# A change to a kernel

A Trainium2 kernel in raw Bass. Each change is traced through the code before it is run; then its result is given, and at the end why.

## The inputs

From the reference program:

~~~python
D_MODEL = 1024
BATCH = 1
SEQ = 256
DEPTH = 1
GRID_W = 64
CTX_LEN = 256
N_BRANCH = 3
BRANCH_WIDTH = D_MODEL // 2
POOL_WINDOWS = (2, 4, 8, 16)
POOL_GROUPS = len(POOL_WINDOWS)
POOL_GROUP_DIM = BRANCH_WIDTH // POOL_GROUPS
DIFF_HEAD_DIM = 64
DIFF_HEADS = BRANCH_WIDTH // (2 * DIFF_HEAD_DIM)
DIFF_V_DIM = 2 * DIFF_HEAD_DIM
DIFF_QK_WIDTH = DIFF_HEADS * 2 * DIFF_HEAD_DIM
DIFF_V_WIDTH = DIFF_HEADS * DIFF_V_DIM
ROPE_AXIS_FREQS = DIFF_HEAD_DIM // 4
ROPE_THETA = 10000.0
Q_BLOCK = 128
RWKV_HEAD = 64
RWKV_HEADS = BRANCH_WIDTH // RWKV_HEAD
RWKV_WIDTH = RWKV_HEADS * RWKV_HEAD
DECAY_LORA = 64
AAA_LORA = 64
GATE_LORA = 128
RWKV_SPLITS = (RWKV_WIDTH, RWKV_WIDTH, RWKV_WIDTH, 2 * DECAY_LORA, 2 * AAA_LORA, GATE_LORA)
RWKV_IN = 3 * RWKV_WIDTH + 2 * DECAY_LORA + 2 * AAA_LORA + GATE_LORA
IN_SPLITS = (BRANCH_WIDTH, DIFF_QK_WIDTH, DIFF_QK_WIDTH, DIFF_V_WIDTH, RWKV_IN, N_BRANCH * D_MODEL)
N_GROUPS = 4
EXPERTS_PER_GROUP = 8
TOP_K = 2
N_MOD = 6
def setup_inputs(seed=0):
    out = dict(first_inputs(seed))
    for name, value in second_inputs(seed + 1).items():
        if name != "x":
            out[name + "_2"] = value
    return out
def setup_inputs(seed=0):
    import zlib
    import numpy as np
    out = dict(_drawn_inputs(seed))
    spreads = {}
    factors = {'norm1_g': 2.801,
     'pool_scale': 2.903,
     'q_norm_g': 6.383,
     'k_norm_g': 5.819,
     'lambda_qk': 8.0,
     'subln_g': 4.424,
     'decay_w2': 4.473,
     'aaa_a2': 3.102,
     'k_k': 3.183,
     'gn_w': 6.814,
     'gn_b': 7.977,
     'mla_q_norm_2': 8.0,
     'mla_kv_norm_2': 8.0,
     'na_rel_bias_2': 28.394,
     'swa_sinks_2': 56.404}
    for name, (base, spread) in spreads.items():
        noise = np.random.default_rng([zlib.crc32(name.encode()), seed]).standard_normal(out[name].shape)
        drawn = base * np.exp(spread * noise) if base else spread * noise
        out[name] = jnp.asarray(drawn.astype(out[name].dtype))
    for name, factor in factors.items():
        out[name] = (out[name] * factor).astype(out[name].dtype)
    return out
~~~

## The kernel

This version passes the check below. Parts that the changes do not touch are left out, as marked.

~~~python
import math
from contextlib import ExitStack
import numpy as np
import concourse.bass as bass
from concourse import mybir
F32 = mybir.dt.float32
U32 = mybir.dt.uint32
I32 = mybir.dt.int32
ALU = mybir.AluOpType
ACT = mybir.ActivationFunctionType
AX = mybir.AxisListType.X
P = 128
D = 1024
KD = D // P
SEQ = 256
CTX = 256
T = CTX + SEQ
LAT = slice(CTX, T)
# ... lines 19 to 21 left out
BW = 512
JT = BW // P
CH = 64
NCH = T // CH
NE, NG, EPG = 32, 4, 8
SLOTS = 64
# ... lines 28 to 34 left out
NEG = -1e30
TILE = 2048
UPT = TILE // P
# ... lines 38 to 73 left out
        before = a < b if d == 0 else a > b
        upto = a <= b if d == 0 else a >= b
        after = a > b if d == 0 else a < b
# ... lines 77 to 88 left out
        lo = np.clip(np.arange(SEQ) - w // 2, 0, SEQ - 1)
        hi = np.clip(np.arange(SEQ) + w // 2 - 1, 0, SEQ - 1)
# ... lines 91 to 94 left out
    out, at = {}, 0
# ... lines 96 to 109 left out
SW1_AT, SW1_W = offsets([("pool_w", 512), ("w2", 512), ("a2", 512), ("g2", 512), ("router", KD * 36)])
SW2_AT, SW2_W = offsets([("q_up", 2 * 768), ("uk", 512), ("uv", 512)])
SW_W = max(SW1_W, SW2_W)
# ... lines 113 to 115 left out
N_MERGE = KD * 3 * (KD + JT)
N_OUT = KD * KD
N_EVEN = 12 * KD + 32
FH = FT // 2
DOWN = [range(lo, min(lo + 4, FH)) for lo in range(0, FH, 4)]
N_FFN = FT * 2 * KD + KD // 2 * len(DOWN) * UPT
N_ODD = 10 * KD
# ... lines 123 to 128 stand in the diff
ARENA = 25344
EXTRA = ARENA - (BODY - RING) * TILE
class Side:
    def __init__(self, nc, eng, name, full, back, chain, reads, named):
        self.nc, self.eng, self.name = nc, eng, name
        self.full, self.back, self.chain = full, back, chain
# ... lines 135 to 142 left out
    def take(self):
        bank, n = self.reads[self.n_read]
        self.n_read += 1
        self.eng.wait_ge(self.full, self.at("full", n))
        return bank
    def gives(self, ins):
        ins.then_inc(self.back, 1)
        self.n_back += 1
        self.eng.wait_ge(self.back, self.at("back_" + self.name, self.n_back))
    def given(self, ins):
        ins.then_inc(self.back, 1)
        self.n_back += 1
    def does(self, ins):
        ins.then_inc(self.chain, 1)
        self.n_chain += 1
        self.eng.wait_ge(self.chain, self.at("chain_" + self.name, self.n_chain))
    def signals(self, ins, name):
        sem = self.named(name)
        ins.then_inc(sem, 1)
        self.own[name] = self.own.get(name, 0) + 1
        self.eng.wait_ge(sem, self.at(name, self.own[name]))
def build(nc, dram, out):
    with ExitStack() as ctx:
# ... lines 166 to 168 left out
        def S(name):
            if name not in sems:
                sems[name] = ctx.enter_context(nc.semaphore(name))
            return sems[name]
# ... lines 173 to 177 left out
        sw = sb("sw", SW_W)
        mod1 = sb("mod1", 96)
        mod2a = sb("mod2a", 96)
        mod2b = sb("mod2b", 96)
# ... lines 182 to 195 left out
        banks = [ctx.enter_context(nc.psum_tensor(f"bank{i}", [P, 512], F32)) for i in range(8)]
        H = Ht[:, :].rearrange("p (k t) -> p k t", k=KD)
        A = At[:, :].rearrange("p (k t) -> p k t", k=KD)
# ... lines 199 to 201 left out
        def Q(name, i=0, n=1):
            o, w = PARAM_AT[name]
            return par[:, o + i:o + i + n]
        def region(base, cols, pattern=None, **kw):
            v = arena[:, base:base + cols]
            return v.rearrange(pattern, **kw) if pattern else v
# ... lines 208 to 210 left out
        ident, ones, blk = C("ident"), C("ones"), C("blk")
# ... lines 212 to 214 left out
        back = {n: S(f"{n}_gave_back") for n in ("act", "dve")}
# ... lines 216 to 227 left out
        tile_free = []
# ... lines 229 to 235 stand in the diff
        v_in = region(4096, 2048, "p (i n) -> p i n", i=4)
        att_out = H[:, 0:4, 0:CTX]
        pool_out = H[:, 4:8, 0:CTX]
# ... lines 239 to 255 left out
        g_out = A[:, 0:4, 0:CTX]
        SC = {}
        for d, spans in enumerate((((15360, 2048), (19456, 1280)), ((20736, 2048), (22784, 2560)))):
# ... lines 259 to 267 left out
            SC[d]["state"] = sw[:, 1024 + 256 * d:1280 + 256 * d].rearrange("p (j n) -> p j n", j=4)
# ... lines 269 to 277 stand in the diff
        logit = region(4096, 72, "p (i n) -> p i n", i=2)
# ... lines 279 to 328 left out
        def ktvt(d):
# ... lines 330 to 341 stand in the diff
                        nm=small[:, MX + 8 * (u % 4):MX + 8 * (u % 4) + 2],
# ... lines 343 to 345 left out
        def pair(u, base, qk, nk, pv, to, bias=None, sink=None, comb=False, need=()):
# ... lines 347 to 356 left out
        def even_pairs():
            out = []
            heads = lambda vv, hp: [lambda x, h=h: vv[:, x, h * 64:(h + 1) * 64] for h in (2 * hp, 2 * hp + 1)]
            for hp in range(4):
                for i in range(4):
                    nk, qs = T if i >= 2 else CTX, slice(i * P, (i + 1) * P)
                    out.append(pair(len(out), ATT2, [(qf[0:96, h, qs], kf[0:96, h, 0:nk]) for h in (2 * hp, 2 * hp + 1)],
                                    nk, heads(mv, hp), osb[:, hp, qs]))
            for hp in range(4):
                for i in range(4):
                    nk, qs = T if i >= 2 else CTX, slice(i * P, (i + 1) * P)
                    bias = [(CTX, nab[:, h, (i - 2) * SEQ:(i - 1) * SEQ]) for h in (2 * hp, 2 * hp + 1)] if i >= 2 else None
                    out.append(pair(len(out), ATT2, [(naq[r, hp, qs], nak[r, hp, 0:nk]) for r in HALF],
                                    nk, heads(nav, hp), osb[:, 4 + hp, qs], bias=bias,
                                    need=(("bias_in", 16),) if i >= 2 else ()))
            return out
# ... lines 373 to 384 left out
        def barrier(side, name, k):
            me = side if isinstance(side, str) else side.name
            eng = {"pe": nc.tensor, "act": nc.scalar, "dve": nc.vector}[me]
            if me != "pe":
                if side.n_back:
                    eng.wait_ge(side.back, side.n_back)
                if side.n_chain:
                    eng.wait_ge(side.chain, side.n_chain)
            eng.nop().then_inc(S(f"{me}_at_phase"), 1)
            for other in ("pe", "act", "dve"):
                if other != me:
                    eng.wait_ge(S(f"{other}_at_phase"), k)
        @block.tensor
        def _(pe):
# ... lines 399 to 407 left out
            def job(reader, own=False):
                b = 7 if own else st["rr"] % st["banks"]
                st["rr"] += not own
                if last_user[b] is not None:
                    who, n = last_user[b]
                    pe.wait_ge(st["back"][who], at("back_" + who, n))
                return b, reader
            def done(j, last):
                b, reader = j
                last.then_inc(st["full"], 1)
                st["n"] += 1
                gave[reader] += 1
                last_user[b] = (reader, gave[reader])
                reads[reader].append((banks[b], st["n"]))
# ... lines 422 to 425 left out
            def unit(n=1):
                u = st["unit"]
                t, o = divmod(u, UPT)
                assert o + n <= UPT
                if o == 0:
                    pe.wait_ge(st["ring"][t % len(st["ring"])], at("tile", 16 * (t // len(st["ring"]) + 1)))
                st["unit"] += n
                if o + n == UPT:
                    st["free"].append(st["n"] + 1)
                if st["loop"] is not None:
                    return slots_x[t][:, o * P:(o + n) * P]
                s = t % RING
                return ring[:, s * TILE + o * P:s * TILE + (o + n) * P]
            def mm(o, l, r, start, stop, **kw):
                return nc.tensor.matmul(o, l, r, start=start, stop=stop, **kw)
            def phase(k):
                if st["n"]:
                    pe.wait_ge(full, st["n"])
                barrier("pe", "", k)
            def modulation_out():
                pe.wait_ge(back["act"], st["rows"])
                j = job("dve")
# ... lines 448 to 466 stand in the diff
                else:
                    done(st["mod"], last)
                    st["rows"] = gave["act"]
# ... lines 470 to 582 left out
            def out_proj(src, n, name):
                marks[name] = dict(gave)
                for m in range(KD):
                    j = job("dve")
                    for k in range(KD):
                        last = mm(banks[j[0]][:, 0:n], unit(), src(k), k == 0, k == KD - 1)
                    done(j, last)
# ... lines 590 to 668 left out
            def first_slab(k):
                if k in (1, 3, 5, 6, 7):
# ... lines 671 to 680 stand in the diff
            project(4, LAT, "act", "n1")
            project(4, LAT, "act")
# ... lines 683 to 685 left out
            for g in range(4):
                pe.wait_ge(S("pool_diff"), g + 1)
# ... lines 688 to 693 stand in the diff
# ... lines 694 to 701 left out
            for x in range(8):
# ... lines 703 to 705 left out
# ... lines 706 to 713 stand in the diff
# ... lines 714 to 716 left out
                if x >= 4:
# ... lines 718 to 721 left out
# ... lines 722 to 734 stand in the diff
                marks["diffnorm"][h] = dict(gave)
# ... lines 736 to 743 left out
            for part, (wname, src) in enumerate((("w2", u_w), ("a2", u_a))):
                for jt in range(4):
# ... lines 746 to 751 left out
                    second_slab(AT_LORA + 4 * part + jt)
            for jt in range(4):
# ... lines 754 to 761 stand in the diff
# ... lines 762 to 765 left out
            for step in range(NCH):
# ... lines 767 to 862 left out
                for d in range(2):
# ... lines 864 to 875 left out
                    if step < NCH - 1:
                        j = job("dve")
                        b = banks[j[0]][:, 0:256].rearrange("p (j n) -> p j n", j=4)
                        for jt in range(4):
                            for hh in range(2):
                                h = slice(64 * hh, 64 * hh + 64)
# ... lines 882 to 887 stand in the diff
# ... lines 888 to 892 left out
            for jt in range(4):
# ... lines 894 to 914 stand in the diff
                    j = job("act")
# ... lines 916 to 923 stand in the diff
# ... lines 924 to 1053 left out
            marks["proj2"] = dict(gave)
# ... lines 1055 to 1061 stand in the diff
            j = job("act")
# ... lines 1063 to 1090 left out
            for i in range(4):
# ... lines 1092 to 1100 stand in the diff
            norm("n5", A, slice(0, T))
            marks["proj3"] = dict(gave)
# ... lines 1103 to 1113 left out
            for x in range(9):
                src = okk[:, LAT] if x == 8 else oq[:, x, :]
                j = job("dve")
# ... lines 1117 to 1123 stand in the diff
            norm("n6", sq_b, LAT)
# ... lines 1125 to 1137 left out
        def _(act):
# ... lines 1139 to 1189 left out
            def attention(name, pairs, between=lambda u: None):
                n = len(pairs)
                for u in range(n + 2):
                    if u < n:
                        it = pairs[u]
                        for x in range(2):
                            act.wait_ge(S("max_" + name), 2 * u + x + 1)
                            if x == 0 and it["sink"] is not None:
                                f(it["aux"], it["aux"], ACT.Exp)
                            b = a.take()
                            a.given(f(it["p"][x][:, 0:it["nk"]], b[:, 0:it["nk"]], ACT.Exp, bias=it["nm"][:, x:x + 1],
                                      accum_out=it["den"][:, x:x + 1]))
                    if 0 <= u - 2 < n:
                        it = pairs[u - 2]
                        for x in range(len(it["pv"])):
                            b = a.take()
                            a.given(f(it["t"][x][:, 0:it["nk"]], b[:, 0:it["nk"]], ACT.Copy))
                    between(u)
# ... lines 1208 to 1211 left out
            def modulation(x):
                if x % KD == KD - 1:
                    b = a.take()
                    a.given(f(rs_t[:, :], b[:, :], ACT.Copy))
# ... lines 1216 to 1221 left out
            act.dma_start(con[:, 2 * P:CONST_W], dram["con"][:, 2 * P:CONST_W]).then_inc(S("tables_in"), 16)
            act.dma_start(sw[:, 0:SW1_W], dram["sw1"]).then_inc(S("small_in"), 16)
# ... lines 1224 to 1231 left out
            for x in range(8):
# ... lines 1233 to 1237 left out
                a.signals(f(qk_sq[:, x % 2, 0:n], src, ACT.Square), "qk_sq")
# ... lines 1239 to 1245 stand in the diff
                        act.wait_ge(S("kk_unit"), jt - 1)
# ... lines 1247 to 1256 stand in the diff
            for h in range(4):
# ... lines 1258 to 1264 left out
            for part, (dst, bias) in enumerate(((LW, "w0"), (AG, "a0"))):
                for jt in range(4):
                    for x in (jt, 4 + jt):
                        if part == 1 and x in (4, 5):
                            act.wait_ge(S("heads_normed"), 2 * (x - 3))
                        b = a.take()
                        a.given(f(dst[:, x, :], b[:, :], ACT.Sigmoid, bias=Q(bias, x)))
                    second_slab(AT_LORA + 4 * part + jt)
# ... lines 1273 to 1289 stand in the diff
                    b = a.take()
                    a.given(f(ktvt(d), b[:, :], ACT.Copy))
                for level in range(4):
                    for d in range(2):
                        b = a.take()[:, :].rearrange("p (j n) -> p j n", j=4)
                        lo = 0 if level < 3 else 64
# ... lines 1296 to 1299 left out
                for key in ("X", "Uu"):
# ... lines 1301 to 1316 stand in the diff
                b = a.take()
                a.given(f(H[:, 2 * k2:2 * k2 + 2, 0:CTX], b[:, :].rearrange("p (k t) -> p k t", k=2), ACT.Copy))
            f(small[:, LM + 6:LM + 7], eps_c[:, 0:1], ACT.Exp)
            for half in range(2):
# ... lines 1321 to 1323 left out
                if half == 0:
# ... lines 1325 to 1328 left out
                    ins.then_inc(S("group_exp"), 1)
            act.wait_ge(S("top_two"), 1)
            f(r8[:, 174:176], r8[:, 172:174], ACT.Exp).then_inc(S("top_exp"), 1)
            act.dma_start(sw[:, 0:SW2_W], dram["sw2"]).then_inc(S("small_in"), 16)
# ... lines 1333 to 1355 left out
            modulate("n3", slice(0, T), mod2a[:, 0:16])
# ... lines 1357 to 1363 stand in the diff
                a.signals(f(osb[:, 4 + x, :], src, ACT.Square), "mla_sq")
            for x in range(2):
                b = a.take()
                a.gives(f(osb[:, 4 + 3 * x, :] if x else rs_t[:, :], b[:, :], ACT.Sqrt, bias=eps_c[:, 0:1],
                          scale=1.0 / (256 if x == 0 else 128)))
# ... lines 1369 to 1373 left out
                a.given(f(kf[0:64, h, :], b[0:64, :], ACT.Copy))
# ... lines 1375 to 1383 stand in the diff
                q = n // 2
# ... lines 1385 to 1393 left out
            act.dma_start(swa_c, dram["swa"]).then_inc(S("band_in"), 16)
            modulate("n5", slice(0, T), mod2b[:, 0:16])
# ... lines 1396 to 1402 stand in the diff
            ffn(SEQ, "f1")
# ... lines 1404 to 1413 left out
        def _(dve):
            v = dve_s
            V = nc.vector
            tt, ts, stt = V.tensor_tensor, V.tensor_scalar, V.scalar_tensor_tensor
            ADD, SUB, MUL, MAX, EQ = ALU.add, ALU.subtract, ALU.mult, ALU.max, ALU.is_equal
# ... lines 1419 to 1422 left out
# ... lines 1423 to 1433 stand in the diff
# ... lines 1434 to 1446 left out
                if late:
# ... lines 1448 to 1454 stand in the diff
                    return
                for k in range(KD + 1):
                    if k < KD:
                        ins = tt(A[:, k, cols], H[:, k, cols], spread[:, 0:n], MUL)
                        if k < KD - 1:
                            ins.then_inc(S("scaled_" + name), 1)
# ... lines 1461 to 1516 left out
            def rotate(dst, cos, sin, tmp, name=None, rows=slice(0, P)):
# ... lines 1518 to 1522 left out
# ... lines 1523 to 1528 stand in the diff
                v.does(V.memset(pads[x], 0.0))
            for g, w in enumerate(POOL_WINDOWS):
                dve.wait_ge(back["act"], marks["proj1"]["act"] + g + 1)
                v.does(V.tensor_copy(pads[0][:, 16:272], pool_in[:, g, :]))
                src, half, lo, hi = pads[0], 1, 1, 287
# ... lines 1534 to 1585 left out
            for x in range(8):
# ... lines 1587 to 1591 left out
# ... lines 1592 to 1599 stand in the diff
                rotate(lat, C("cos64"), C("sin64"), pads[2][:, 0:SEQ], "rotated")
                if x >= 5:
# ... lines 1602 to 1622 stand in the diff
                dve.wait_ge(back["act"], marks["diffnorm"][h]["act"] + 1)
# ... lines 1624 to 1630 stand in the diff
                r = RKs[:, jt, :]
                v.does(tt(r, AG[:, jt, LAT], AG[:, 4 + jt, LAT], ADD))
                v.does(ts(r, r, Q("k_a", jt), oneka[:, jt:jt + 1], MUL, ADD))
# ... lines 1634 to 1641 stand in the diff
# ... lines 1642 to 1644 left out
                if d == 0:
                    ins = tt(e4, cumt, lw, SUB)
                else:
                    v.does(tt(l3, tots[:, x, :].unsqueeze(2).broadcast_to((P, NCH, CH)), c3, SUB))
                    ins = tt(cumt, e4, lw, ADD)
# ... lines 1650 to 1658 left out
                tt(ARL[:, x, :, 64:128], e1[:, LAT].rearrange("p (c n) -> p c n", c=4),
# ... lines 1660 to 1668 stand in the diff
# ... lines 1669 to 1712 left out
            v.does(ts(mean, mean, 1.0 / 64, None, MUL))
# ... lines 1714 to 1722 stand in the diff
                    jt = 2 * half + x
                    ins = ts(rwo[:, jt, :], b[:, x, :], Q("gn_w", jt), Q("gn_b", jt), MUL, ADD)
                v.gives(ins)
            for jt in range(4):
# ... lines 1727 to 1746 stand in the diff
# ... lines 1747 to 1879 left out
            for k2 in range(4):
                b = v.take()[:, :].rearrange("p (k t) -> p k t", k=2)
                for x in range(2):
                    k = 2 * k2 + x
                    c = 16 * 5 + 2 * k
                    ins = stt(out=H[:, k, LAT], in0=b[:, x, :], scalar=mod1[:, c:c + 1], in1=H[:, k, LAT],
# ... lines 1886 to 1888 left out
            norm("n3", slice(0, T), mod2a, 1)
# ... lines 1890 to 1896 stand in the diff
# ... lines 1897 to 1909 left out
# ... lines 1910 to 1918 stand in the diff
# ... lines 1919 to 2017 left out
# ... lines 2018 to 2024 stand in the diff
# ... lines 2025 to 2029 left out
        def _(sp):
# ... lines 2031 to 2035 left out
            def straight(lo, hi):
                for t in range(lo, hi):
                    if t >= RING:
                        sp.wait_ge(full, tile_free[t - RING])
                    load(t, w[t + NE * EXP_TILES if t >= PRE else t])
# ... lines 2041 to 2050 stand in the diff
            for t in range(PRE - RING, PRE):
                sp.wait_ge(full, tile_free[t])
                first_round(t % RING)
            def again(i, before, tile):
                sp.wait_ge(full_x, before * PER["n"] + (free_x[i] - PER["n"]))
                sp.dma_start(slots_x[i], w[bass.ds(tile, 1)].rearrange("a p n -> (a p) n")).then_inc(ring_x[i], 16)
# ... lines 2057 to 2059 left out
            sp.wait_ge(S("listed"), 1)
            n_spare = sp.value_load(spare_at, min_val=1, max_val=SPARE)
            sp.wait_ge(S("spare_listed"), 1)
            with nc.sync.Fori(0, n_spare) as it:
                expert = sp.value_load(item_expert[0:1, bass.ds(it, 1)], min_val=0, max_val=NE - 1)
                for i in range(BODY):
                    if i % 2 == 0:
                        again(i, it + FIRST, expert * EXP_TILES + (PRE + i // 2))
                    else:
                        sp.wait_ge(full_x, (it + FIRST) * PER["n"] + (free_x[i] - PER["n"]))
                        sp.nop().then_inc(ring_x[i], 16)
            n_rounds = rounds(sp)
            sp.wait_ge(full_x, n_rounds * PER["n"] + free_x[RING - 1] - PER["n"])
            straight(PRE, N_TILES)
def pack(inputs):
    g = {k: np.asarray(v) for k, v in inputs.items()}
    def units(w):
        k, m = w.shape
        return w.reshape(k // P, P, m // P, P).transpose(2, 0, 1, 3).reshape(-1, P, P)
    def wide(w):
        k, n = w.shape
        return w.reshape(k // P, P, n // P, P).transpose(0, 2, 1, 3).reshape(-1, P, P)
    def slabs(w):
        k, m = w.shape
# ... lines 2084 to 2100 stand in the diff
    def ffn(l):
# ... lines 2102 to 2147 left out
    xin2 = g["ctx_2"][0].reshape(2, P, D).transpose(1, 0, 2).reshape(P, 2 * D)
# ... lines 2149 to 2153 left out
    bias = g["na_rel_bias_2"][0][:, kr_ - qr_ + 7, np.clip(kc - qc + 15, 0, 30)]
    bias = np.where(seen[None], bias, np.float32(NEG))
# ... lines 2156 to 2161 left out
    dram = {n: nc.dram_tensor("in_" + n, a.shape, F32, kind="ExternalInput").ap() for n, a in arrays.items()}
# ... lines 2163 to 2172 left out
~~~

## The check

Each version is built for the chip and then run in the instruction-level simulator with its race detector on. The run must end, and the outputs must be finite and agree with the reference within bounds. A version can fail by a data race, a semaphore race, a deadlock, NaN or inf, wrong values, a read of memory that it has not written, or a refusal by the build. The simulator fills memory that was never written with NaN and refuses most reads of bytes that still belong to an earlier tile.

## Change 1, to the kernel above

~~~diff
--- before.py
+++ after.py
@@ -123,6 +123,20 @@
 PRE = (3 * N_ADA + N_QKVP + N_RW + N_MERGE + N_OUT) // UPT
 POST = (N_EVEN + N_OUT + N_FFN + N_ODD + N_OUT + N_FFN) // UPT
 ADA = N_ADA // UPT
+MODS = 3 * ADA
+IN_ROUND = 3
+WITH_DIFF, WITH_NORM, WITH_LORA = (0, 2, 2, 2, 2, 2, 2, 2, 2, 1, 1), (1, 1, 1, 1), (1, 1, 1, 0, 1, 1, 1, 0)
+STEPS = WITH_DIFF + WITH_NORM + WITH_LORA
+AT_NORM, AT_LORA = len(WITH_DIFF), len(WITH_DIFF) + len(WITH_NORM)
+AT_STEPS = KD + 8 * IN_ROUND
+def round_tiles(x):
+    return range(KD + IN_ROUND * x, KD + IN_ROUND * (x + 1))
+def step_tiles(i):
+    return range(AT_STEPS + sum(STEPS[:i]), AT_STEPS + sum(STEPS[:i + 1]))
+EARLY = 6
+LEFT = range(AT_STEPS + sum(STEPS), MODS)
+TAKEN = (1, 2, 3, 5, 6, 8, 9, 10, 12)
+BEHIND = [("pairs", range(0, 2)), ("mods", LEFT[:-KD]), ("pairs", range(2, 4)), ("mods", LEFT[-KD:]), ("pairs", range(4, 6))]
 N_TILES = PRE + POST
 for _n in (N_ADA, N_QKVP, N_RW, N_MERGE, N_OUT, N_EVEN, N_FFN, N_ODD):
     assert _n % UPT == 0
@@ -229,7 +243,11 @@
         act_s = Side(nc, nc.scalar, "act", full, back["act"], chain["act"], reads["act"], S)
         dve_s = Side(nc, nc.vector, "dve", full, back["dve"], chain["dve"], reads["dve"], S)
         cond1 = region(22784, KD * 32, "p (k n) -> p k n", k=KD)
-        cond2 = A[:, 4, 0:CTX].rearrange("p (k n) -> p k n", k=KD)
+        c2t, C2 = sw[:, SW1_W:SW_W], 27
+        merged = [A[:, k, 0:CTX] for k in (5, 6, 7, 4)] + [sw[:, 1536 + 256 * i:1792 + 256 * i] for i in range(2)] + [
+            region(1536 + 256 * i, 256) for i in range(2)]
+        gate_s = region(20480, 256)
+        xtok2 = region(10496, 2048)
         pool_in = region(0, 1024, "p (j t) -> p j t", j=JT)
         q_in = region(1024, 1024, "p (j t) -> p j t", j=JT)
         k_in = region(2048, 2048, "p (j t) -> p j t", j=JT)
@@ -269,9 +287,18 @@
         ysum = sw[:, 0:1024].rearrange("p (c j n) -> p c j n", c=4, j=4)
         rk_t = u_r
         rwo = region(8192, 1024, "p (j t) -> p j t", j=4)
+        def gate_at(m, n):
+            if n == 0:
+                return merged[m]
+            return gate_s if n == 1 and m < EARLY else sig[:, (m - EARLY if n == 1 else m + KD - EARLY) % 6, :]
+        def gates_before(m, n):
+            if n == 0:
+                return 0
+            if n == 1:
+                return m if m < EARLY else 0
+            return max(0, m + KD - 5) if m + KD - EARLY >= 6 else 0
         ysq = region(9216, 1024, "p (x n) -> p x n", x=16)
         sig = region(0, 6 * 256, "p (x t) -> p x t", x=6)
-        merged = region(1536, 2048, "p (k t) -> p k t", k=KD)
         sq_m = region(4096, KD * SEQ, "p (k t) -> p k t", k=KD)
         tok2 = region(0, 2048, "p (i n) -> p i n", i=2)
         yacc = region(2048, 2048, "p (i n) -> p i n", i=2)
@@ -330,12 +357,6 @@
             o = 19456 if d == 0 else 22784
             return region(o + 256, 512)
         marks = {}
-        SECOND = 2 * ADA
-        with_diff, with_norm, with_lora = (0, 2, 2, 2, 2, 2, 2, 2, 2, 1, 1), (1, 1, 1, 1), (1, 1, 1, 0, 1, 1, 1, 0)
-        steps = with_diff + with_norm + with_lora
-        AT_NORM, AT_LORA = len(with_diff), len(with_diff) + len(with_norm)
-        def tiles_of(i):
-            return range(sum(steps[:i]), sum(steps[:i + 1]))
         def work(u, base):
             at = lambda o: [region(base + o + 512 * i, 512) for i in range(2)]
             return dict(p=at(1024 * (u % 3)), t=at(3072 + 1024 * (u % 2)),
@@ -448,19 +469,19 @@
                 for c in range(4):
                     last = nc.tensor.transpose(banks[j[0]][:, c * P:(c + 1) * P], rs_t[:, c * P:(c + 1) * P], ident)
                 done(j, last)
-            def modulation(x, of, cond, flush=True):
-                if x and x % KD == 0 and flush:
+            def modulation(g):
+                k = g % KD
+                if k == 0 and g > KD:
                     modulation_out()
-                if x == of:
-                    return
-                k = x % KD
                 if k == 0:
                     st["mod"] = job("act", own=True)
+                if g == ADA:
+                    pe.wait_ge(S("silu_c2"), 1)
+                cond = cond1[:, k, :] if g < ADA else c2t[:, C2 * k:C2 * k + 32]
                 b = banks[st["mod"][0]]
                 ws = unit(UPT)
-                for g in range(4):
-                    last = mm(b[32 * g:32 * g + 32, :], cond[:, k, :], ws[:, g * 512:(g + 1) * 512],
-                              k == 0, k == KD - 1)
+                for c in range(4):
+                    last = mm(b[32 * c:32 * c + 32, :], cond, ws[:, c * 512:(c + 1) * 512], k == 0, k == KD - 1)
                 if k < KD - 1:
                     last.then_inc(full, 1)
                     st["n"] += 1
@@ -671,10 +692,10 @@
                     y = {1: 0, 3: 1, 5: 2, 6: 3, 7: 4}[k]
                     if y == 0:
                         pe.wait_ge(S("silu_c"), 1)
-                    modulation(y, ADA, cond1)
+                    modulation(y)
             norm("n1", sq_t, slice(0, T), each=first_slab)
             for x in range(5, KD):
-                modulation(x, ADA, cond1)
+                modulation(x)
             modulation_out()
             st["banks"] = 8
             marks["proj1"] = dict(gave)
@@ -688,6 +709,7 @@
                 j = job("dve")
                 last = mm(banks[j[0]][:, 0:SEQ], sw1["pool_w"][:, g * P:(g + 1) * P], w1a[:, g, :], True, True)
                 done(j, last)
+            pooled = gave["dve"]
             st["banks"] = 7
             pe.wait_ge(S("tables_in"), 16)
             rooted, keys_rooted = [], []
@@ -706,8 +728,8 @@
                 last = mm(banks[j[0]][:, 0:n], blk, qk_sq[:, x % 2, 0:n], True, True)
                 done(j, last)
                 rooted.append(gave["act"])
-                for y in (KD + 2 * x, KD + 2 * x + 1):
-                    modulation(y, ADA, cond1, flush=y > KD)
+                for g in round_tiles(x):
+                    modulation(g)
                 rwkv_tile(2 * x)
                 pe.wait_ge(S("qk_normed"), x + 1)
                 src = q_in[:, x, :] if x < 4 else k_in[:, x - 4, LAT]
@@ -722,13 +744,10 @@
                     done(j, last)
                     keys_rooted.append(gave["act"])
                 rwkv_tile(2 * x + 1)
-            modulation_out()
             pe.wait_ge(S("rotated"), 8)
             def second_slab(i):
-                for y in tiles_of(i):
-                    if y == 0:
-                        pe.wait_ge(S("silu_c2"), 1)
-                    modulation(y, SECOND, cond2)
+                for g in step_tiles(i):
+                    modulation(g)
             attention("diff", diff_pairs(), second_slab)
             marks["diffnorm"] = {}
             for h in range(4):
@@ -754,8 +773,32 @@
                 j = job("act")
                 last = mm(banks[j[0]][:, 0:SEQ], sw1["g2"][:, jt * P:(jt + 1) * P], u_g, True, True)
                 done(j, last)
-            for x in range(sum(steps), SECOND + 1):
-                modulation(x, SECOND, cond2)
+            branch = [lambda k: pool_out[:, k, :], lambda k: att_out[:, k, :], lambda k: rwo[:, k, :]]
+            marks["gated"] = {}
+            def gated(m, n):
+                j = job("act")
+                for k in range(KD):
+                    last = mm(banks[j[0]][:, 0:SEQ], unit(), A[:, k, LAT], k == 0, k == KD - 1)
+                done(j, last)
+                marks["gated"][m, n] = gave["act"]
+                j = job("dve")
+                for k in range(JT):
+                    if n == 2 and m == 0:
+                        pe.wait_ge(S("rwkv_out"), k + 1)
+                    last = mm(banks[j[0]][:, 0:SEQ], unit(), branch[n](k), k == 0, k == JT - 1)
+                done(j, last)
+            pe.wait_ge(back["dve"], pooled)
+            pe.wait_ge(S("heads_normed"), 4)
+            for what, of in BEHIND:
+                if what == "mods":
+                    for g in of:
+                        modulation(g)
+                else:
+                    for m in of:
+                        gated(m, 0)
+                        if m == EARLY - 2:
+                            modulation_out()
+                        gated(m, 1)
             phase(1)
             st["banks"] = 8
             def quad(o, l, r, start=True, stop=True):
@@ -882,6 +925,9 @@
                                 mm(b[h, jt, :], w["bt"][h, jt, :], w["Uu"][h, jt, :], True, False)
                                 last = mm(b[h, jt, :], w["kt"][h, jt, :], w["vt"][h, jt, :], False, True)
                         done(j, last)
+            marks["scanned"] = st["n"]
+            for n in range(2):
+                gated(EARLY, n)
             pe.wait_ge(S("y_normed"), 1)
             for half in range(2):
                 j = job("dve")
@@ -894,21 +940,12 @@
                 j = job("dve")
                 last = mm(banks[j[0]][:, 0:SEQ], blk, rk_t[:, jt, :], True, True)
                 done(j, last)
-            phase(2)
-            marks["merge"] = dict(gave)
-            branch = [lambda k: pool_out[:, k, :], lambda k: att_out[:, k, :], lambda k: rwo[:, k, :]]
+            for n in range(2):
+                gated(EARLY + 1, n)
             for m in range(KD):
-                for n in range(3):
-                    j = job("act")
-                    for k in range(KD):
-                        last = mm(banks[j[0]][:, 0:SEQ], unit(), A[:, k, LAT], k == 0, k == KD - 1)
-                    done(j, last)
-                    j = job("dve")
-                    for k in range(JT):
-                        last = mm(banks[j[0]][:, 0:SEQ], unit(), branch[n](k), k == 0, k == JT - 1)
-                    done(j, last)
-            pe.wait_ge(S("branch_mixed"), 3 * KD)
-            out_proj(lambda k: merged[:, k, :], SEQ, "res_n2")
+                gated(m, 2)
+            pe.wait_ge(S("gate_mixed"), 2 * KD)
+            out_proj(lambda k: merged[k], SEQ, "res_n2")
             def second_context():
                 pe.wait_ge(S("x2_in"), 16)
                 for k2 in range(4):
@@ -916,8 +953,8 @@
                     for k in (2 * k2, 2 * k2 + 1):
                         for i in range(2):
                             o = (k % 2) * SEQ + i * P
-                            c = (k % 2) * P
-                            last = nc.tensor.transpose(banks[j[0]][:, o:o + P], A[:, 4 * i + k // 2, c:c + P], ident)
+                            c = i * D + k * P
+                            last = nc.tensor.transpose(banks[j[0]][:, o:o + P], xtok2[:, c:c + P], ident)
                     done(j, last)
             norm("n2", sq_m, LAT, between=second_context)
             js = [job("dve"), job("dve")]
@@ -1055,7 +1092,7 @@
             project(4, slice(0, T), "dve", "n3")
             project(8, slice(0, T), "act")
             project_tok("act")
-            phase(3)
+            phase(2)
             pe.wait_ge(S("small_in"), 32)
             marks["mla"] = dict(gave)
             pe.wait_ge(S("mla_sq"), 2)
@@ -1092,9 +1129,9 @@
                 j = job("act")
                 last = mm(banks[j[0]][:, :], ckv[:, i * P:(i + 1) * P], sw2["uv"], True, True)
                 done(j, last)
+            phase(3)
+            attention("even", even_pairs())
             phase(4)
-            attention("even", even_pairs())
-            phase(5)
             out_proj(lambda k: osb[:, k, :], T, "res_n4")
             norm("n4", sq_b, slice(0, T))
             ffn(T, "f0", "n4")
@@ -1117,7 +1154,7 @@
                 last = mm(banks[j[0]][:, 0:SEQ], C("perm64"), src, True, True)
                 done(j, last)
             drained()
-            phase(6)
+            phase(5)
             attention("swa", swa_pairs())
             drained()
             out_proj(lambda k: oo[:, k, :], SEQ, "res_n6")
@@ -1239,7 +1276,8 @@
                 b = a.take()
                 a.gives(f(rs2[:, x % 2, 0:n], b[:, 0:n], ACT.Sqrt, bias=eps_c[:, 2:3] if x < 4 else eps_c[:, 0:1],
                           scale=1.0 if x < 4 else 1.0 / 64))
-                modulation(KD + 2 * x + 1)
+                for g in round_tiles(x):
+                    modulation(g)
                 if x >= 4:
                     jt = x - 4
                     if jt >= 2:
@@ -1247,10 +1285,15 @@
                     b = a.take()
                     a.given(f(e3 if jt % 2 == 0 else e4, b[:, :], ACT.Sqrt))
             def second_slab(i):
-                for y in tiles_of(i):
-                    modulation(y)
+                for g in step_tiles(i):
+                    modulation(g)
+            def gated(m, n):
+                if gates_before(m, n):
+                    act.wait_ge(S("gate_mixed"), gates_before(m, n))
+                b = a.take()
+                a.given(f(gate_at(m, n), b[:, 0:SEQ], ACT.Tanh, scale=0.5))
             attention("diff", diff_pairs(), second_slab)
-            second_slab(len(with_diff) - 1)
+            second_slab(AT_NORM - 1)
             act.wait_ge(S("diff_evac"), 1)
             for h in range(4):
                 a.signals(f(w1b[:, h, :], w1a[:, h, :], ACT.Square), "diff_sq")
@@ -1273,17 +1316,19 @@
             for jt in range(4):
                 b = a.take()
                 a.given(f(g_out[:, jt, :], b[:, 0:SEQ], ACT.Copy))
-            left = list(range(sum(steps), SECOND))
-            ends = [y for y in left if y % KD == KD - 1]
-            when = dict(zip((0, 3, 7)[3 - len(ends):], ends))
+            def early(lo, hi):
+                for i in range(lo, hi):
+                    gated(i // 2, i % 2)
+                    if i in (3, 7):
+                        modulation(LEFT[-KD - 1] if i == 3 else LEFT[-1])
+            early(0, TAKEN[0])
             for x in range(8):
                 act.wait_ge(S("cumulated"), x + 1)
                 f(dch[:, x, :], tots[:, x, :], ACT.Exp, scale=LOG_DECAY)
                 f(e1, cumt, ACT.Exp, scale=LOG_DECAY)
                 f(e2, e4, ACT.Exp, scale=LOG_DECAY)
                 a.signals(f(e3, cumt, ACT.Exp, scale=-LOG_DECAY), "exps")
-                if x in when:
-                    modulation(when[x])
+                early(TAKEN[x], TAKEN[x + 1])
             barrier(a, "", 1)
             for step in range(NCH):
                 for d in range(2):
@@ -1301,16 +1346,16 @@
                     for d in range(2):
                         b = a.take()[:, 0:256].rearrange("p (j n) -> p j n", j=4)
                         a.given(f(SC[d][key], b, ACT.Copy))
+            gated(EARLY, 0)
+            act.dma_start(xtok2, dram["xin2"]).then_inc(S("x2_in"), 16)
             act.wait_ge(S("y_var"), 1)
             a.signals(f(small[:, GNC:GNC + 16], small[:, GNC:GNC + 16], ACT.Sqrt, bias=eps_c[:, 1:2], scale=1.0 / 64),
                       "y_std")
-            barrier(a, "", 2)
-            act.dma_start(A[:, :, 0:CTX], dram["xin2"].rearrange("p (k t) -> p k t", k=KD)).then_inc(S("x2_in"), 16)
-            for i in range(3 * KD):
-                if i >= 6:
-                    act.wait_ge(S("branch_mixed"), i - 5)
-                b = a.take()
-                a.given(f(sig[:, i % 6, :], b[:, 0:SEQ], ACT.Sigmoid))
+            gated(EARLY, 1)
+            for n in range(2):
+                gated(EARLY + 1, n)
+            for m in range(KD):
+                gated(m, 2)
             norm("n2", sq_m, LAT, after="res_n2")
             modulate("n2", LAT, mod1[:, 48:64])
             for k2 in range(4):
@@ -1357,7 +1402,7 @@
             copies(4, lambda j: naq[:, j, :], 64 ** -0.5)
             copies(4, lambda j: nak[:, j, :])
             copies(4, lambda i: nav[:, i, :])
-            barrier(a, "", 3)
+            barrier(a, "", 2)
             act.dma_start(arena[:, 14336:18432], dram["nab"]).then_inc(S("bias_in"), 16)
             for x in range(3):
                 src = pq[:, x, :] if x < 2 else ckv
@@ -1375,9 +1420,9 @@
             for i in range(4):
                 b = a.take()
                 a.given(f(mv[:, i, :], b[:, :], ACT.Copy))
+            barrier(a, "", 3)
+            attention("even", even_pairs())
             barrier(a, "", 4)
-            attention("even", even_pairs())
-            barrier(a, "", 5)
             norm("n4", sq_b, slice(0, T), after="res_n4")
             modulate("n4", slice(0, T), mod2a[:, 48:64])
             def ffn(n, name):
@@ -1396,7 +1441,7 @@
             copies(8, lambda j: oq[:, j, :], 64 ** -0.5)
             copies(1, lambda j: okk)
             copies(1, lambda j: region(2560, 512))
-            barrier(a, "", 6)
+            barrier(a, "", 5)
             attention("swa", swa_pairs())
             norm("n6", sq_b, LAT, after="res_n6")
             modulate("n6", LAT, mod2b[:, 48:64])
@@ -1423,11 +1468,13 @@
             v.does(V.memset(eps_c[:, 2:3], 64 * EPS))
             v.signals(V.memset(eps_c[:, 1:2], GN_EPS), "eps_set")
             dve.wait_ge(S("params_in"), 32)
-            def modulation(x, m, bias):
-                if x and x % KD == 0:
-                    g = slice(32 * (x // KD - 1), 32 * (x // KD))
+            def modulation(g):
+                if g and g % KD == 0:
+                    matrix, slab = divmod(g // KD - 1, ADA // KD)
+                    to, bias = ((mod1, "b_ada"), (mod2a, "mod_b0"), (mod2b, "mod_b1"))[matrix]
+                    at = slice(32 * slab, 32 * slab + 32)
                     b = v.take()[:, :].rearrange("p (c g r) -> p c g r", c=4, g=4)[:, :, :, 0:2]
-                    mv_, bv = (z[:, g].rearrange("p (g c x) -> p c g x", c=4, g=4) for z in (m, bias))
+                    mv_, bv = (z[:, at].rearrange("p (g c x) -> p c g x", c=4, g=4) for z in (to, Q(bias, 0, 96)))
                     v.given(tt(mv_, b, bv, ADD))
             def norm(name, cols, m, part, g=None):
                 n = cols.stop - cols.start
@@ -1448,7 +1495,7 @@
                     for k in range(KD):
                         ins = tt(A[:, k, cols], H[:, k, cols], spread[:, 0:n], MUL)
                     v.gives(ins)
-                    modulation(KD, mod1, Q("b_ada", 0, 96))
+                    modulation(KD)
                     dve.wait_ge(back["dve"], v.n_back)
                     coefficients()
                     v.signals(V.memset(small[:, LM + 5:LM + 6], 0.0), "coef_n1")
@@ -1523,6 +1570,10 @@
                 ins = tt(dst, dst, tmp, ADD)
                 v.signals(ins, name) if name else v.does(ins)
             norm("n1", slice(0, T), mod1, 1, Q("norm1_g", 0, 8))
+            v.does(V.memset(c2t, 0.0))
+            dve.wait_ge(S("second_silu"), 1)
+            v.signals(V.tensor_copy(c2t[:, 0:C2 * KD].rearrange("p (k n) -> p k n", k=KD)[:, :, 0:2],
+                                    Q("c2", 0, 16).rearrange("p (k x) -> p k x", x=2)), "silu_c2")
             dve.wait_ge(S("tables_in"), 16)
             dve.wait_ge(S("counts_in"), 16)
             for x in range(4):
@@ -1592,8 +1643,9 @@
                 v.does(V.reciprocal(r, r))
                 v.signals(stt(out=src, in0=src, scalar=Q("q_norm_g" if x < 4 else "k_norm_g"), in1=r,
                               op0=MUL, op1=MUL), "qk_normed")
-                if x == 4:
-                    modulation(2 * KD, mod1, Q("b_ada", 0, 96))
+                for g in round_tiles(x):
+                    if g > KD:
+                        modulation(g)
                 if x >= 4:
                     keys_squared(x - 4)
                 shift(2 * x)
@@ -1602,21 +1654,28 @@
                     unit_keys(x - 5)
                 if 2 * x + 1 < NRW:
                     shift(2 * x + 1)
-            modulation(ADA, mod1, Q("b_ada", 0, 96))
             unit_keys(3)
-            v.does(V.memset(cond2, 0.0))
-            dve.wait_ge(S("second_silu"), 1)
-            v.signals(V.tensor_copy(cond2[:, :, 0:2], Q("c2", 0, 16).rearrange("p (k x) -> p k x", x=2)), "silu_c2")
+            v.does(ts(mod1[:, 32:48], mod1[:, 32:48], 0.5, None, MUL))
             v.signals(V.memset(small[:, LM + 5:LM + 6], 0.0), "shifted")
             v.does(ts(oneka, Q("k_a", 0, 4), -1.0, 1.0, MUL, ADD))
-            def second_modulation(y):
-                if y <= ADA:
-                    modulation(y, mod2a, Q("mod_b0", 0, 96))
+            def second_slab(i):
+                for g in step_tiles(i) if i >= 0 else ():
+                    modulation(g)
+            def gated(m, n):
+                b = v.take()
+                dve.wait_ge(back["act"], marks["gated"][m, n])
+                z = gate_at(m, n)
+                ins = stt(out=z, in0=z, scalar=1.0, in1=b[:, 0:SEQ], op0=ADD, op1=MUL)
+                if n == 0:
+                    v.gives(ins)
                 else:
-                    modulation(y - ADA, mod2b, Q("mod_b1", 0, 96))
-            def second_slab(i):
-                for y in tiles_of(i) if i >= 0 else ():
-                    second_modulation(y)
+                    v.gives(ins)
+                    v.signals(tt(merged[m], merged[m], z, ADD), "gate_mixed")
+            def early(lo, hi):
+                for i in range(lo, hi):
+                    gated(i // 2, i % 2)
+                    if i in (7, 8):
+                        modulation(LEFT[-KD] if i == 7 else MODS)
             attention("diff", diff_pairs(), second_slab)
             v.signals(V.memset(small[:, LM + 5:LM + 6], 0.0), "diff_evac")
             for h in range(4):
@@ -1624,7 +1683,7 @@
                 v.does(V.reciprocal(dstd[:, h, :], dstd[:, h, :]))
                 v.does(ts(dstd[:, h, :], dstd[:, h, :], Q("subln_g"), 1 - LAM_INIT, MUL, MUL))
                 v.signals(tt(att_out[:, h, :], w1a[:, h, :], dstd[:, h, :], MUL), "heads_normed")
-            for i in range(AT_NORM, len(steps)):
+            for i in range(AT_NORM, len(STEPS)):
                 second_slab(i)
             dve.wait_ge(back["act"], marks["lora"][1, 3])
             for jt in range(4):
@@ -1634,8 +1693,7 @@
                 v.does(ts(r, r, oneka[:, jt:jt + 1], None, ADD))
                 v.does(tt(r, r, u_k[:, jt, LAT], MUL))
                 v.does(stt(out=r, in0=r, scalar=Q("r_k", jt), in1=u_r[:, jt, :], op0=MUL, op1=MUL))
-            flush = [y for y in range(sum(steps), SECOND) if y and y % KD == 0]
-            when = dict(zip((1, 4)[2 - len(flush):], flush))
+            early(0, TAKEN[0])
             for x in range(8):
                 d, jt = divmod(x, 4)
                 lw, ag = LW[:, x, :], AG[:, x, :]
@@ -1660,9 +1718,7 @@
                    u_r[:, jt, :].rearrange("p (c n) -> p c n", c=4), MUL)
                 tt(ag, ag, e3, MUL)
                 v.does(tt(lw, lw, e3, MUL))
-                if x in when:
-                    second_modulation(when[x])
-            second_modulation(SECOND)
+                early(TAKEN[x], TAKEN[x + 1])
             for jt in range(4):
                 v.does(V.tensor_copy(rk_t[:, jt, :], RKs[:, jt, :]))
             barrier(v, "", 1)
@@ -1714,9 +1770,11 @@
             v.does(tt(y16, y16, b16(mean), SUB))
             v.does(tt(ysq, y16, y16, MUL))
             v.signals(V.tensor_reduce(var, ysq, AX, ADD), "y_var")
+            gated(EARLY, 0)
             dve.wait_ge(S("y_std"), 1)
             v.does(V.reciprocal(var, var))
             v.signals(tt(y16, y16, b16(var), MUL), "y_normed")
+            gated(EARLY, 1)
             for half in range(2):
                 b = v.take()[:, :].rearrange("p (j t) -> p j t", j=2)
                 for x in range(2):
@@ -1727,20 +1785,11 @@
                 b = v.take()
                 v.gives(tt(bon[:, 0:SEQ], b[:, 0:SEQ], u_v[:, jt, LAT], MUL))
                 v.does(tt(rwo[:, jt, :], rwo[:, jt, :], bon[:, 0:SEQ], ADD))
-                v.does(tt(rwo[:, jt, :], rwo[:, jt, :], g_out[:, jt, :], MUL))
-            barrier(v, "", 2)
+                v.signals(tt(rwo[:, jt, :], rwo[:, jt, :], g_out[:, jt, :], MUL), "rwkv_out")
+            for n in range(2):
+                gated(EARLY + 1, n)
             for m in range(KD):
-                for n in range(3):
-                    i = 3 * m + n
-                    b = v.take()
-                    dve.wait_ge(back["act"], marks["merge"]["act"] + i + 1)
-                    s_ = sig[:, i % 6, :]
-                    v.gives(tt(s_, s_, b[:, 0:SEQ], MUL))
-                    if n == 0:
-                        ins = V.tensor_copy(merged[:, m, :], s_)
-                    else:
-                        ins = tt(merged[:, m, :], merged[:, m, :], s_, ADD)
-                    v.signals(ins, "branch_mixed")
+                gated(m, 2)
             def residual(m, part, cols, x=None):
                 n = cols.stop - cols.start
                 for k in range(KD):
@@ -1890,7 +1939,7 @@
             for x in range(4):
                 b = v.take()
                 v.given(V.tensor_copy(pq[:, x, :] if x < 2 else ckv if x == 2 else krt, b[:, :]))
-            barrier(v, "", 3)
+            barrier(v, "", 2)
             rq, rk = rs_t, osb[:, 7, :]
             dve.wait_ge(back["act"], marks["mla"]["act"] + 1)
             v.does(V.reciprocal(rq[:, :], rq[:, :]))
@@ -1910,9 +1959,9 @@
             for g in range(4):
                 rotate(qf[R32, 2 * g:2 * g + 2, LAT], turn(C("cos32")), turn(C("sin32")),
                        osb[R32, 6, :].rearrange("p (h t) -> p h t", h=2), rows=R32)
+            barrier(v, "", 3)
+            attention("even", even_pairs())
             barrier(v, "", 4)
-            attention("even", even_pairs())
-            barrier(v, "", 5)
             residual(mod2a, 2, slice(0, T))
             def weights_summed(name, m, part):
                 t = marks["tile_" + name] + m
@@ -2018,7 +2067,7 @@
             for x in range(9):
                 rotate(okk[:, LAT] if x == 8 else oq[:, x, :], C("cos64"), C("sin64"), rtmp)
             v.does(ts(negsink, Q("sinks", 0, 16), -1.0, None, MUL))
-            barrier(v, "", 6)
+            barrier(v, "", 5)
             attention("swa", swa_pairs())
             residual(mod2b, 2, LAT)
             weights_summed("f1", 0, 0)
@@ -2041,10 +2090,9 @@
             def first_round(i):
                 sp.dma_start(slots_x[i], w[PRE + (i % 2) * EXP_TILES + i // 2]).then_inc(ring_x[i], 16)
             sp.wait_ge(S("x_in"), 16)
-            middle = PRE - (N_MERGE + N_OUT) // UPT + 9
+            middle = PRE - 4
             straight(0, middle)
-            for side in ("pe", "act", "dve"):
-                sp.wait_ge(S(f"{side}_at_phase"), 2)
+            sp.wait_ge(S("rwkv_out"), JT)
             for i in range(RING, BODY):
                 first_round(i)
             straight(middle, PRE)
@@ -2084,17 +2132,20 @@
         return w.reshape(k // P, P, m // TILE, UPT, P).transpose(2, 0, 3, 1, 4).reshape(-1, P, P)
     w_in = g["w_in"][0]
     gates, branch = w_in[:, 3968:7040], g["w_br"][0]
-    merge = []
     gate_u = [units(gates[:, n * D:(n + 1) * D]).reshape(KD, KD, P, P) for n in range(3)]
     br_u = [units(branch[n]).reshape(KD, JT, P, P) for n in range(3)]
-    for m in range(KD):
-        for n in range(3):
-            merge += [gate_u[n][m], br_u[n][m]]
-    ada = slabs(g["w_ada"][0]).reshape(ADA, UPT, P, P)
+    gated = lambda m, n: [gate_u[n][m], br_u[n][m]]
+    mods = np.concatenate([slabs(z) for z in (g["w_ada"][0], g["mod_w_2"][0], g["mod_w_2"][1])])
+    mods = mods.reshape(MODS, UPT, P, P)
     rw = np.concatenate([units(w_in[:, 2048:3968]), np.zeros((KD, P, P), np.float32)]).reshape(8, UPT, P, P)
-    behind = [z for x in range(8) for z in (ada[KD + 2 * x], ada[KD + 2 * x + 1], rw[x])]
-    parts = [ada[:KD].reshape(-1, P, P), units(w_in[:, 0:1536]), wide(w_in[:, 1536:2048])] + behind + [
-             slabs(g["mod_w_2"][0]), slabs(g["mod_w_2"][1])] + merge + [units(g["w_out"][0])]
+    behind = [z for x in range(8) for z in [*mods[round_tiles(x).start:round_tiles(x).stop], rw[x]]]
+    behind += [mods[i] for i in range(AT_STEPS, LEFT.start)]
+    for what, of in BEHIND:
+        behind += [mods[i] for i in of] if what == "mods" else [z for m in of for n in range(2) for z in gated(m, n)]
+    merge = [z for m in (EARLY, EARLY + 1) for n in range(2) for z in gated(m, n)]
+    merge += [z for m in range(KD) for z in gated(m, 2)]
+    parts = [mods[:KD].reshape(-1, P, P), units(w_in[:, 0:1536]), wide(w_in[:, 1536:2048])] + behind + merge + [
+             units(g["w_out"][0])]
     for e in range(NE):
         dn = g["w_exp_down"][0, e]
         parts += [wide(g["w_exp_gate"][0, e]), wide(g["w_exp_up"][0, e]), wide(dn[:, 0:512]), wide(dn[:, 512:1024])]
~~~

### Trace

1. Hunks in order.
- Constants: 72 modulation tiles (MODS), rounds, steps, LEFT, TAKEN and BEHIND.
- Buffers: `c2t` in `sw`, `merged` as a list, `gate_s`, `xtok2`.
- `gate_at` and `gates_before` choose gate buffers and reuse waits; the old `tiles_of` goes.
- PE `modulation(g)` uses one global index; rounds take three tiles.
- `gated` is added before phase 1, after the scan and after the bonus; old phase 2 goes and later phases are renumbered.
- `second_context` reads `xtok2`.
- ACT uses Tanh with scale 0.5; DVE uses `(z+1)*b` and halves `mod1[:, 32:48]`.
- New semaphores are `gate_mixed` and `rwkv_out`. SP waits for `rwkv_out`. The packing follows.

2. Tile counts. ADA is 24 (three slabs of KD=8 for 96 columns), so MODS=72. Rounds cover 8+3x: x=0 takes 8..10, x=2 takes 14..16, x=7 takes 29..31. AT_STEPS=8+24=32. STEPS sums to 18+4+6=28, so the steps take 32..59 and LEFT is 60..71. `pack` emits mods[:8], three per round with `rw[x]`, then 32..59, then BEHIND. The order agrees with the PE.

3. Does `unit(UPT)` always start on a tile? One `gated` takes 8+4=12 units. Two values of m with two n give 48 units, three tiles, so every mods block starts aligned. The tail has 4*12+8*12=144 units, nine tiles, then 64 units of `out_proj`, four tiles. `middle = PRE - 4` is exactly the start of the output projection.

4. Flushes. PE calls `modulation_out` after tile 7, then when `k == 0 and g > KD`: g=16, 24, 32, 40, 48, 56, 64, and once by hand at m=4. DVE takes g=8 in norm n1, 16 and 24 in rounds x=2 and x=5, 32..56 in steps, 64 after i=7, and 72 after i=8. PE issues gated 0..3, tiles 60..63, gated 4..7, then flush 64, tiles 64..71, gated(4,0), flush, gated(4,1). ACT takes row 63 after i=3 and row 71 after i=7. All three agree. `divmod(g // KD - 1, 3)` sends g=24 to matrix 0 slab 2 and g=32 to matrix 1 slab 0.

5. Overlapped conditioning columns. SW1_W is 2048+288=2336 and SW_W is 2560, so `c2t` has 224 columns. The last slice is 189..221, in bounds. Columns 27 and 28 of one slice hold the next k's values, so output rows 27 and 28 of each group are polluted. DVE reads only `[:, :, :, 0:2]`, so those rows are discarded. The memset fills all 224 columns, the copy follows, and PE waits `silu_c2` at g==24. The first sw load ends at 2336; the second comes after the router. The place where ACT raises `second_silu` is left out, so whether the earlier DVE wait depends on later DVE work is not visible.

6. Sigmoid. The identity is 0.5*(1+tanh(z/2)). ACT gives tanh(z/2), DVE forms (t+1)*b, and all three branches carry a factor of 2. `ts(mod1[:, 32:48], ..., 0.5` halves the gate of part 2, which multiplies the linear `out_proj` output. Slab 1 was written at g=16 in round 2, with the bias added before the halving. Several later DVE jobs in rounds 3..7 precede the halving. The arithmetic holds.

7. Can the early loop deadlock? TAKEN has nine entries; x=0 handles i=1, x=2 handles 3 and 4, x=4 handles 6 and 7, x=7 handles 10 and 11. ACT i=3 waits `gate_mixed`>=1, given by DVE at i=1 in x=0. ACT i=7 in x=4 waits 3, given by DVE i=5 in x=3. ACT i=11 in x=7 waits 5, given by DVE i=9 in x=6. Each awaited event lies in an earlier trip. PE needs a bank from seven jobs back, which both readers have already passed in the same schedule.

8. Gate buffer reuse. For n=2 the sig slot is (m+2)%6. m=4 uses slot 0, last used by (6,1), the seventh `gate_mixed`; `gates_before` returns 7. m=5 returns 8 for (7,1). m=6 returns 9, the first n=2 mix, which used slot 2. m=7 returns 10. The total is 16, matching `2 * KD` at PE.

9. New homes of `merged`. Slots A[:,5,6,7,4] in the context columns avoid `g_out` in A[:,0:4]. ACT's write follows `a.take()`, whose full count comes after all earlier projections; matmuls complete in program order by the Trainium skill's TensorE page. sw[1536:2048] is g2, last read before BEHIND; state is 1024..1535 and the router starts at 2048. `gate_s` at 20480..20735 lies in the first direction's scan span; barrier 1 separates it, after DVE has signalled the last mix. The temporaries of the exponent loop are defined in lines left out.

10. Removed barrier 2. PE's reads of `rwo` are covered by `pe.wait_ge(S("rwkv_out"), k + 1)`; `pool_out` by `pooled`; `att_out` by `heads_normed` 4. SP waits `rwkv_out` 4: DVE has then finished `u_v` and `g_out`, and has taken the bonus results, so PE's scan reads are over. Everything PE needs before that has tiles below `middle`, so SP cannot wait on itself.

11. Tail order. PE: gated(6,0), gated(6,1), two halves, four bonuses, gated(7,0), gated(7,1), then n=2. DVE takes them in that order. ACT does gated(6,0), waits `y_var`, signals `y_std`, then gated(6,1). DVE raises `y_var` before its gated(6,0), so no cycle forms.

12. `xtok2` occupies 10496..12543, beyond `rwo` and `ysq` (ending at 10240). ACT issues the DMA after taking a job that follows the scan, so PE has finished with those columns. That explains why `marks["scanned"]` is read nowhere. Could DVE still use them, through `u_v` or `bon`? Their placement is left out, as is the use of columns 0..2047 during the tail, where sig and merged[6] are now written without a barrier. The layout [p, i*1024+d] matches `c = i * D + k * P`.

13. Later phases renumber 3,4,5,6 to 2,3,4,5 on all three engines alike, and SP no longer names them.

14. Weighing. No printed line gives a fault. The riskiest new accesses are the tail writes to `sig`, merged[6] and `xtok2` without the old barrier; the PE side is closed by `b = a.take()` in `gated(EARLY, 0)`, while the DVE side rests on hidden offsets. A race there would be the likeliest failure. The forecast is a pass.

Verdict before the run: it passes the check (chance of passing: 75 in 100).

### Result

The version passed the check.

## Why change 1 passed

A near version deadlocked:

~~~text
DeadlockException: Deadlock detected!
simulate(): machine quiescent with 51 timeline(s) still parked — deadlock:
  core 0 I-10822: parked on SemWait { wait: SyncWait { sync_type: semaphore, id: 205, ant_name: Some("cumulated"), wait_mode: sem_ge_imm, wait_value: Some(4), wait_reg: None }, receive_overhead_ns: 8 }
  core 0 I-1200: parked on SemWait { wait: SyncWait { sync_type: semaphore, id: 104, ant_name: Some("dve_gave_back"), wait_mode: sem_ge_imm, wait_value: Some(48), wait_reg: None }, receive_overhead_ns: 29 }
[cut]
~~~

From that version to this one:

~~~diff
--- before.py
+++ after.py
@@ -137,5 +137,5 @@
 LEFT = range(AT_STEPS + sum(STEPS), MODS)
 TAKEN = (1, 2, 3, 5, 6, 8, 9, 10, 12)
-BEHIND = [("pairs", range(0, 2)), ("mods", LEFT[:5]), ("pairs", range(2, 4)), ("mods", LEFT[5:]), ("pairs", range(4, 6))]
+BEHIND = [("pairs", range(0, 2)), ("mods", LEFT[:-KD]), ("pairs", range(2, 4)), ("mods", LEFT[-KD:]), ("pairs", range(4, 6))]
 N_TILES = PRE + POST
 for _n in (N_ADA, N_QKVP, N_RW, N_MERGE, N_OUT, N_EVEN, N_FFN, N_ODD):
@@ -1321,5 +1321,5 @@
                     gated(i // 2, i % 2)
                     if i in (3, 7):
-                        modulation(LEFT[4] if i == 3 else LEFT[-1])
+                        modulation(LEFT[-KD - 1] if i == 3 else LEFT[-1])
             early(0, TAKEN[0])
             for x in range(8):
@@ -1676,5 +1676,5 @@
                     gated(i // 2, i % 2)
                     if i in (7, 8):
-                        modulation(LEFT[5] if i == 7 else MODS)
+                        modulation(LEFT[-KD] if i == 7 else MODS)
             attention("diff", diff_pairs(), second_slab)
             v.signals(V.memset(small[:, LM + 5:LM + 6], 0.0), "diff_evac")
~~~

The code's own counting rule decides it: each reader must take PSUM jobs in the order PE issues them, since `take()` just advances `n_read`. ACT evacuates a modulation row only when `x % KD == KD - 1`; DVE takes a flush only when `g % KD == 0`. `LEFT` is 60..71, so with ACT's call after i=3 and DVE's after i=7 the block must be cut at 63/64. `("mods", LEFT[:-KD])` cuts there, with `LEFT[-KD - 1]` = 63 on ACT and `LEFT[-KD]` = 64 on DVE.

The near version used `LEFT[:5]`, so PE issued 60..64 with the flush at 64. `LEFT[4]` = 64 makes ACT's call take nothing; `LEFT[5]` = 65 does the same on DVE. ACT's gated i=4 then consumes row 63's job, and DVE's i=4 takes the flush. DVE next waits for `marks["gated"][2, 0]`, one ACT give-back more than ACT has made. ACT's next one is i=5, in trip x=3, behind `act.wait_ge(S("cumulated"), x + 1)` = 4, which DVE would signal only after i=4. The message shows exactly that wait, `cumulated` at 4. The park on `dve_gave_back` at 48 is likely PE waiting behind DVE; the message names no engine.

The trace in hindsight. The forecast was right. Step 4 decided it: it matched PE's job order with ACT's rows 63 and 71 and DVE's flushes 64 and 72, the very agreement that the near version broke. Step 7 supplied the trips (x=2 handles i=3 and 4, x=3 handles i=5) on which the near version's cycle closes.



Steps 5, 9 and 12 left points on omitted lines: where `second_silu` is raised, the loop's temporaries, and the placement of `u_v` and `bon`. Step 7's remark on banks seven jobs back was asserted without a recount. The pass settles these for the simulator: no stall at `second_silu`, and no race reported on `sig`, `merged` or `xtok2`. A chip run is not run.

To carry over. When work is interleaved between engines that consume jobs by position, recompute for each engine the indices at which its helper really takes a job, and match them with the producer's order; an index on which the helper does nothing, used where a job is due, shifts every later take.
